# A change to a kernel

A Trainium2 kernel in Tile. Each change is traced through the code before it is run; then its result is given, and at the end why.

## The inputs

From the reference program:

~~~python
D_MODEL = 1024
BATCH = 1
SEQ = 256
DEPTH = 1
SB_HEADS = 8
SB_HEAD_DIM = 64
SB_WIDTH = SB_HEADS * SB_HEAD_DIM
DIFF_HEADS = 4
DIFF_HEAD_DIM = 64
DIFF_V_DIM = 2 * DIFF_HEAD_DIM
DIFF_QK_WIDTH = DIFF_HEADS * 2 * DIFF_HEAD_DIM
DIFF_V_WIDTH = DIFF_HEADS * DIFF_V_DIM
N_BRANCHES = 2
IN_WIDTH = 3 * SB_WIDTH + 2 * DIFF_QK_WIDTH + DIFF_V_WIDTH + N_BRANCHES * D_MODEL
Q_BLOCK = 128
N_EXPERTS = 32
TOP_K = 4
D_EXPERT = D_MODEL
SWIGLU_LIMIT = 7.0
SWIGLU_ALPHA = 1.702
RMS_EPS = 1e-6
N_MOD = 6
kernel_name = 'hybrid_sb_diffattn_moe_block'
_drawn_inputs = setup_inputs
def setup_inputs(seed: int = 0) -> dict:
    key = jax.random.key(seed)
    ks = jax.random.split(key, 24)
    D = D_MODEL
    L = DEPTH
    def nrm(k, shape, std):
        return jax.random.normal(k, shape, jnp.float32) * std
    return {
        'x': nrm(ks[0], (BATCH, SEQ, D), 1.0),
        'c': nrm(ks[1], (BATCH, D), 1.0),
        'w_mod': nrm(ks[2], (L, D, N_MOD * D), 0.5 * D ** -0.5),
        'b_mod': nrm(ks[3], (L, N_MOD * D), 0.01),
        'g_pre_mix': 1.0 + nrm(ks[4], (L, D), 0.05),
        'g_post_mix': 1.0 + nrm(ks[5], (L, D), 0.05),
        'w_in': nrm(ks[6], (L, D, IN_WIDTH), D ** -0.5),
        'lambda_q1': nrm(ks[7], (L, DIFF_HEAD_DIM), 0.1),
        'lambda_k1': nrm(ks[8], (L, DIFF_HEAD_DIM), 0.1),
        'lambda_q2': nrm(ks[9], (L, DIFF_HEAD_DIM), 0.1),
        'lambda_k2': nrm(ks[10], (L, DIFF_HEAD_DIM), 0.1),
        'g_subln': 1.0 + nrm(ks[11], (L, DIFF_V_DIM), 0.05),
        'w_branch_sb': nrm(ks[12], (L, SB_WIDTH, D), SB_WIDTH ** -0.5),
        'w_branch_diff': nrm(ks[13], (L, DIFF_V_WIDTH, D), DIFF_V_WIDTH ** -0.5),
        'w_out': nrm(ks[14], (L, D, D), D ** -0.5),
        'g_pre_ffn': 1.0 + nrm(ks[15], (L, D), 0.05),
        'g_post_ffn': 1.0 + nrm(ks[16], (L, D), 0.05),
        'w_router': nrm(ks[17], (L, D, N_EXPERTS), D ** -0.5),
        'b_router': nrm(ks[18], (L, N_EXPERTS), 0.01),
        'w_gate_up': nrm(ks[19], (L, N_EXPERTS, D, 2 * D_EXPERT), D ** -0.5),
        'b_gate_up': nrm(ks[20], (L, N_EXPERTS, 2 * D_EXPERT), 0.01),
        'w_down': nrm(ks[21], (L, N_EXPERTS, D_EXPERT, D), D_EXPERT ** -0.5),
        'b_down': nrm(ks[22], (L, N_EXPERTS, D), 0.01),
    }
def setup_inputs(seed=0):
    import zlib
    import numpy as np
    out = dict(_drawn_inputs(seed))
    spreads = {}
    factors = {'lambda_k1': 200.0,
     'lambda_q2': 8.0,
     'lambda_k2': 8.0,
     'g_post_ffn': 4.062,
     'b_router': 2.814,
     'b_gate_up': 8.0,
     'b_down': 8.0,
     'lambda_q1': 64.0}
    for name, (base, spread) in spreads.items():
        noise = np.random.default_rng([zlib.crc32(name.encode()), seed]).standard_normal(out[name].shape)
        drawn = base * np.exp(spread * noise) if base else spread * noise
        out[name] = __import__('jax').numpy.asarray(drawn.astype(out[name].dtype))
    for name, factor in factors.items():
        out[name] = (out[name] * factor).astype(out[name].dtype)
    return out
~~~

## The kernel

This version passes the check below. Parts that the changes do not touch are left out, as marked.

~~~python
from contextlib import ExitStack
import concourse.bass as bass
import concourse.tile as tile
from concourse import mybir
from concourse._compat import with_exitstack
FT = mybir.dt.float32
FR = mybir.dt.float32r
I32 = mybir.dt.int32
U32 = mybir.dt.uint32
AF = mybir.ActivationFunctionType
OP = mybir.AluOpType
AX = mybir.AxisListType
PSUM = bass.MemoryType.PSUM
D = 1024
S = 256
NK = D // 128
E = 32
TOPK = 4
EPS = 1e-6
LAM_INIT = 0.2
N_SPLIT = 2
EXP_LN = "natural_log_exp_and_others"
N_LATE = 6
CHUNKS = ((64, 32), (96, 32), (128, 64), (192, 64))
class Slots:
    def __init__(self, nc):
        self.nc = nc
        self.items = []
        self.queue = {}
        self.gone = set()
        self.pools = {}
        self.tiles = {}
        self.parts = {}
        self.halves = {}
        self.issued = 0
    def occupant(self, name, slot):
        self.queue.setdefault(slot, []).append(name)
    def add(self, src, shape, slot, pieces=1):
        self.items.append((src, shape, slot, pieces))
        self.occupant(len(self.items) - 1, slot)
        return len(self.items) - 1
    def ready(self, name, slot):
        q = self.queue[slot]
        at = q.index(name)
        return slot in self.pools and all(o in self.gone for o in q[:at])
    def pump(self):
        while self.issued < len(self.items):
# ... lines 48 to 50 left out
            t = self.pools[slot].tile([128] + list(shape), FT, name=f"w{slot}", tag=f"w{slot}")
            if not isinstance(src, list):
                src = [src[:, i * shape[0] // pieces:(i + 1) * shape[0] // pieces] for i in range(pieces)]
            n = shape[0] // len(src)
            parts = [(t[:, i * n:(i + 1) * n], part) for i, part in enumerate(src)]
            self.tiles[self.issued] = t
            self.parts[self.issued] = parts
            now = parts[:len(parts) // 2] if self.issued in self.halves else parts
            for i, at in self.halves.items():
                if at == self.issued:
                    now = now + self.parts[i][len(self.parts[i]) // 2:]
            for dst, part in now:
                self.nc.sync.dma_start(dst, part)
            self.issued += 1
    def again(self, i, slot):
        src, shape, _, _ = self.items[i]
        self.tiles[i] = self.pools[slot].tile([128] + list(shape), FT, name=f"w{slot}", tag=f"w{slot}")
        self.nc.sync.dma_start(self.tiles[i], src)
    def data(self, name, slot, shape, dt=FT):
        assert self.ready(name, slot), name
        return self.pools[slot].tile(shape, dt, name=name, tag=f"w{slot}")
    def done(self, *names):
        self.gone.update(names)
        self.pump()
    def get(self, i):
        return self.tiles[i]
@with_exitstack
def hybrid_layer(ctx: ExitStack, tc: tile.TileContext, x, c, w_mod, b_mod, g_pre_mix, g_post_mix,
# ... lines 79 to 82 left out
    mm = nc.tensor.matmul
    W = Slots(nc)
    def rows_of(src, q, n):
        return src[q * n * 128:(q + 1) * n * 128].rearrange("(k p) f -> p k f", p=128)
    def pairs_of(src, q, n):
        return src[q * n * 128:(q + 1) * n * 128].rearrange("(p k) f -> p k f", k=n)
    def mod_item(g, q, slot, pieces=1):
        c0, width = MODS[g]
        n = 4096 // width
        i_mod.setdefault(g, []).append(W.add(rows_of(w_mod[0, :, c0:c0 + width], q, n), (n, width), slot, pieces))
    def win_item(g, slot, pieces=1):
        i_win.append(W.add(w_in[0, :, g * 512:(g + 1) * 512].rearrange("(k p) f -> p k f", p=128), (8, 512), slot,
                           pieces))
    MODS = {"g": (2048, 1024), "h": (3072, 1024), "s": (4096, 1024), "f": (5120, 1024)}
# ... lines 97 to 109 left out
    W.halves = {i: i_mod["a", 1][0] for i in i_win}
# ... lines 111 to 115 left out
    for name, slot in (("sb", 4), ("df", 5), ("gt", 6), ("yT", 7)):
# ... lines 117 to 122 left out
    def moe_slot():
        return order[(len(W.items) - i_moe) % len(order)]
    i_gu, i_dn = {}, {}
# ... lines 126 to 131 left out
    early = ctx.enter_context(tc.tile_pool(name="early", bufs=1))
    for slot in range(8):
        W.pools[slot] = early
    keep = ctx.enter_context(tc.tile_pool(name="keep", bufs=1))
    small = ctx.enter_context(tc.tile_pool(name="small", bufs=2))
    nc.scalar.preload_act_table_set(EXP_LN)
    first = W.data("y1", 6, [128, 3, D])
    rows = first[:89, 2, 0:128]
    tokens = ExitStack()
    xt = tokens.enter_context(tc.tile_pool(name="tokens", bufs=1, side="right")).tile([128, 2, D], FT, name="xt")
    r0 = 0
    cuts = {}
    for name, src in (("c", c), ("b_mod", b_mod), ("g_pre_mix", g_pre_mix), ("g_post_mix", g_post_mix),
                      ("g_pre_ffn", g_pre_ffn), ("g_post_ffn", g_post_ffn), ("g_subln", g_subln)):
# ... lines 146 to 155 left out
    def feature(k, base=0):
        at = base + k // 2 * 256 + k % 2
        return slice(at, at + 255, 2)
    ident = keep.tile([128, 128], FT, name="ident")
# ... lines 160 to 162 left out
    ones = keep.tile([128, 128], FT, name="ones")
    nc.vector.memset(ones, 1.0)
    eps = keep.tile([128, 1], FT, name="eps")
    nc.vector.memset(eps, EPS)
    iota = keep.tile([128, S], FT, name="iota")
    nc.gpsimd.iota(iota, pattern=[[1, S]], base=1, channel_multiplier=0, allow_small_or_imprecise_dtypes=True)
    cols = keep.tile([128, 89], FT, name="cols")
    modc = keep.tile([128, 48], FT, name="modc")
    af = keep.tile([128, NK], FT, name="af")
    bcol = keep.tile([128, E * 16], FT, name="bcol")
    br = keep.tile([128, E], FT, name="br")
    nc.gpsimd.dma_start(br, bass.AP(tensor=b_router.tensor, offset=b_router.offset, ap=[[0, 128], [1, E]]))
    ggf = keep.tile([128, NK], FT, name="ggf")
    comb = keep.tile([128, 2, E], FT, name="comb")
    rank = keep.tile([128, 2, E], FT, name="rank")
    cnt = keep.tile([1, 2, E + 1], I32, name="cnt")
    rs = keep.tile([128, 2], FT, name="rs")
    m8 = keep.tile([128, 2, 8], FT, name="m8")
    oh = keep.tile([128, 2, TOPK, E], FT, name="oh")
    msk = keep.tile([128, 2, E], FT, name="msk")
    def col(name, n=NK):
        return cols[:, cuts[name]:cuts[name] + n]
    state_act = {}
    def rstd_of(ssum, n, name, w=1, more=None, out=None):
        r = small.tile([128, w], FT, name=name + "_r") if out is None else out
        bias = eps
        if more is not None:
            bias = small.tile([128, 1], FT, name="rb")
            nc.scalar.activation(bias, more, AF.Identity, bias=eps, scale=1.0 / n)
        nc.scalar.activation(r, ssum, AF.Ln, bias=bias, scale=1.0 / n)
        state_act["exp"] = nc.scalar.activation(r, r, AF.Exp, scale=-0.5)
        return r
    class Mod:
        def __init__(self, g, psp, sbp, mtag, ptag, stag):
            self.g, self.psp, self.sbp, self.ptag, self.stag = g, psp, sbp, ptag, stag
            self.c0, self.width = MODS[g]
            self.w = self.width // 4
            self.ps = psp.tile([128, self.w], FT, name="ps_mod", tag=mtag)
        def step(self, q):
            n = 4096 // self.width
            wt = W.get(i_mod[self.g][q])
            for kk in range(n):
                k = q * n + kk
                for s in range(4):
                    state_act["step"] = mm(self.ps[32 * s:32 * s + 32, :], cact[:, k, :],
                                           wt[:, kk, self.w * s:self.w * (s + 1)],
                                           start=(k == 0), stop=(k == NK - 1), skip_group_check=True)
            W.done(i_mod[self.g][q])
        def spread(self, k):
            wt = W.get(i_mod[self.g][k // 4])[:, k % 4, :]
            if k == 0:
                self.acc = self.sbp.tile([128, self.width], FT, name="mod_acc", tag="macc", bufs=1)
                nc.vector.tensor_scalar(self.acc, wt, sg[:, k:k + 1], None, op0=OP.mult)
            else:
                nc.vector.scalar_tensor_tensor(self.acc, wt, sg[:, k:k + 1], self.acc, op0=OP.mult, op1=OP.add)
            if k % 4 == 3:
                W.done(i_mod[self.g][k // 4])
        def gather_spread(self):
            for s in range(4):
                mm(self.ps[32 * s:32 * s + 32, :], ones[:, :32], self.acc[:, self.w * s:self.w * (s + 1)],
                   start=True, stop=True, skip_group_check=True)
            self.finish()
        def finish(self):
            rw = self.sbp.tile([128, self.w], FT, name="mod_rows", tag=self.stag)
            nc.vector.tensor_copy(rw, self.ps)
            nj = self.w // 128
            pt = self.psp.tile([128, nj, 128], FT, name="ps_modt", tag=self.ptag)
# ... lines 230 to 238 left out
    def mod(m):
        return modc[:, 8 * m:8 * m + 8]
    def bcast_row(dst, colt, psp, ptag, copy=nc.vector.tensor_copy):
        for h in range(2):
            pb = psp.tile([128, 4, 128], FT, name="ps_bc", tag=ptag)
            for j in range(4):
                k = 4 * h + j
                nc.tensor.transpose(pb[:, j, :], colt[:, k:k + 1].to_broadcast([128, 128]), ident)
            copy(dst[h], pb.rearrange("p a b -> p (a b)"))
    hx = ctx.enter_context(tc.tile_pool(name="hx", bufs=1))
    left = ExitStack()
    mq = left.enter_context(tc.tile_pool(name="mixl", bufs=1))
    dram = ctx.enter_context(tc.tile_pool(name="dram", bufs=1, space=bass.MemoryType.DRAM))
    x1_far = dram.tile([128, 2, D], FT, name="x1_far")
    def late_slot(slot):
        W.pools[slot] = ctx.enter_context(tc.tile_pool(name=f"late{slot}", bufs=1))
        W.pump()
    def close_left():
        left.close()
        late_slot(8)
    with tc.tile_pool(name="mix", bufs=1, side="right") as mp, \
            tc.tile_pool(name="work", bufs=3, side="right") as wk, \
            tc.tile_pool(name="psp", bufs=3, space=PSUM) as psp, tc.tile_pool(name="psa", bufs=4, space=PSUM) as psa, \
            tc.tile_pool(name="psm", bufs=1, space=PSUM) as psm:
        def proj_ps(shape, name):
            return psp.tile(shape, FT, name=name, tag="p")
        def att_ps(shape, name):
            return psa.tile(shape, FT, name=name, tag="a")
        def wk3(shape, name, dt=FT):
            return wk.tile(shape, dt, name=name, tag="tc", bufs=3)
        cact = mp.tile([128, NK, 32], FT, name="cact")
        wra = mp.tile([128, NK, E], FT, name="wra")
        cst = mp.tile([128, E], FT, name="cst")
        sumi = mp.tile([128, E], FT, name="sumi")
        nc.vector.tensor_reduce(sumi, ident.rearrange("p (s e) -> p e s", e=E), AX.X, OP.add)
        wr = mp.tile([128, NK, E], FT, name="wr")
        nc.gpsimd.dma_start(wr.rearrange("p (q k) e -> p q (k e)", k=2),
                            w_router[0].rearrange("(q p k) e -> p q (k e)", p=128, k=2))
        nuinc = mp.tile([128, 128], FT, name="nuinc")
# ... lines 278 to 280 left out
        ustr = mp.tile([128, 128], FT, name="ustr")
        nc.gpsimd.tensor_tensor(ustr, ones, nuinc, op=OP.add)
        nones = mp.tile([128, 128], FT, name="nones")
        nc.vector.memset(nones, -1.0)
        dist = mp.tile([128, 384], FT, name="dist")
# ... lines 286 to 292 left out
        lv = mp.tile([128, 4, 64], FT, name="lv")
        for i, src in enumerate((lambda_q1, lambda_k1, lambda_q2, lambda_k2)):
            nc.gpsimd.dma_start(lv[:, i, :], bass.AP(tensor=src.tensor, offset=src.offset, ap=[[0, 128], [1, 64]]))
        y1 = first[:, 0:2, :]
        for t in range(2):
            ss = small.tile([128, 1], FT, name="ss")
# ... lines 299 to 309 left out
        pc = psm.tile([128, 128], FT, name="ps_c", tag="m")
        nc.tensor.transpose(pc[:, :89], rows, ident[:89, :89])
        nc.vector.tensor_copy(cols, pc[:, :89])
        pc2 = psm.tile([128, 2, 12], FT, name="ps_c2", tag="m")
        for j in range(2):
            nc.tensor.transpose(pc2[:, j, :], rows2[:, j:j + 255:2], ident[:12, :12])
        for i, n, at in ((0, 8, cuts["b_mod"] + 24), (8, 4, cuts["g_pre_ffn"])):
            nc.vector.tensor_copy(cols[:, at:at + 2 * n].rearrange("p (s j) -> p j s", j=2), pc2[:, :, i:i + n])
        W.done("y1")
        sg = mp.tile([128, NK], FT, name="sg")
# ... lines 320 to 324 left out
        am = mp.tile([128, NK], FT, name="am")
        hT = hx.tile([128, 2, NK, S], FR, name="hT", tag="hT")
        def mod_half(g, half):
            m = Mod((g, half), psm, wk, "m", "m", "tc")
            m.step(0)
            m.finish()
        def make_h(half):
            ks = slice(4 * half, 4 * half + 4)
            nc.vector.scalar_tensor_tensor(am[:, ks], mod(1)[:, ks], 1.0, col("g_pre_mix")[:, ks], op0=OP.add,
                                           op1=OP.mult)
            for k in range(4 * half, 4 * half + 4):
                hx = wk3([128, S], "hx")
                nc.scalar.activation(hx, pys[k // 2][:, k % 2, :], AF.Identity, bias=mod(0)[:, k:k + 1],
                                     scale=am[:, k:k + 1])
                nc.vector.tensor_copy(hT[:, 0, k, :], hx)
                state_act["h"] = nc.vector.tensor_tensor(hT[:, 1, k, :], hx, hT[:, 0, k, :].bitcast(FT),
                                                         op=OP.subtract)
        def split(w):
            hi = mq.tile(list(w.shape), FR, name="whi", tag="wh", bufs=N_SPLIT)
            lo = mq.tile(list(w.shape), FR, name="wlo", tag="wl", bufs=N_SPLIT)
            nc.scalar.copy(hi, w)
            nc.vector.tensor_tensor(lo, w, hi.bitcast(FT), op=OP.subtract)
            return hi, lo
        def passes(w_pair, x_pair):
            return ((w_pair[0], x_pair[0]), (w_pair[0], x_pair[1]), (w_pair[1], x_pair[0]))
# ... lines 350 to 373 left out
        def next_quarter():
            split_ahead(N_SPLIT)
            return ready.pop(0)
# ... lines 377 to 404 left out
        def to(dst, scale=None):
            def evac(f0, ps):
                if f0:
                    nc.vector.tensor_scalar(dst[:, f0:f0 + 2, :], ps, scale or 1.0, None, op0=OP.mult)
                else:
                    nc.scalar.activation(dst[:, f0:f0 + 2, :], ps, AF.Copy, scale=scale or 1.0)
            return evac
# ... lines 412 to 433 left out
        def diagonal(t):
            dg = t.rearrange("p (a b) -> p a b", b=128)[:, 0:3:2, :]
            nc.gpsimd.affine_select(out=dg, in_=dg, pattern=[[0, 2], [1, 128]], compare_op=OP.is_gt, fill=0.0,
                                    base=0, channel_multiplier=-1)
        def sb_z(hp):
# ... lines 439 to 446 left out
            for s in range(2):
                ab = wk.tile([128, 384], FT, name="ab", tag="ta", bufs=4)
# ... lines 449 to 451 left out
                rm = wk.tile([128, 384], FT, name="rm", tag="tb", bufs=2)
# ... lines 453 to 456 left out
        def sb_c(hp):
            pzs, rms = sbt[hp]
            aTs = []
            for pz, rm in zip(pzs, rms):
                mm(pz, nuinc, rm, start=False, stop=False, skip_group_check=True)
                mm(pz[:, 128:256], nones, rm[:, 256:384], start=False, stop=True, skip_group_check=True)
                aT = wk3([128, 384], "aT")
                nc.scalar.activation(aT, pz, AF.Exp)
                diagonal(aT)
                aTs.append(aT)
            sbt[hp] = aTs
# ... lines 468 to 481 left out
        lp = mp.tile([128, 2, 64], FT, name="lp")
        ls = mp.tile([128, 2], FT, name="ls")
        lam = mp.tile([128, 1], FT, name="lam")
        gsub = mp.tile([128, 1], FT, name="gsub")
        def find_lambda():
            with tc.issue_after(state_act["h"].ins):
                nc.vector.tensor_tensor(lp, lv[:, 0:4:2, :], lv[:, 1:4:2, :], op=OP.mult)
            nc.vector.tensor_reduce(ls, lp, AX.X, OP.add)
            nc.scalar.activation(ls, ls, AF.Exp)
            nc.vector.tensor_tensor(lam, ls[:, 0:1], ls[:, 1:2], op=OP.subtract)
            nc.vector.tensor_scalar(lam, lam, LAM_INIT, None, op0=OP.add)
            nc.vector.tensor_scalar(gsub, col("g_subln", 1), 1.0 - LAM_INIT, None, op0=OP.mult)
        dft = {}
        cut = (slice(0, 128), slice(128, 384))
        def df_z(h):
            qd, kd, _ = data["df"]
            slope = 2.0 ** (-2.0 * (h + 1))
            mx = small.tile([128, 2, 2], FT, name="mx")
            sm = small.tile([128, 2, 2], FT, name="sm")
# ... lines 501 to 506 left out
            for s in range(2):
                z = wk.tile([128, 384], FT, name="z", tag="ta", bufs=4)
# ... lines 509 to 522 left out
        def df_o(h):
# ... lines 524 to 528 left out
            wT = wk.tile([128, 384], FT, name="wT", tag="tb", bufs=2)
# ... lines 530 to 536 left out
            sd = small.tile([128, 2], FT, name="sd")
# ... lines 538 to 545 left out
        def df_t(h):
            od = dft[h]
            yd = data["yd"]
            pt = att_ps([128, S], "ps_ot")
            for qb in range(2):
                nc.tensor.transpose(pt[:, qb * 128:(qb + 1) * 128], od[:, qb, :], ident)
            nc.scalar.activation(yd[0][:, h, :], pt, AF.Copy, scale=gsub)
            nc.vector.scalar_tensor_tensor(yd[1][:, h, :], pt, gsub, yd[0][:, h, :].bitcast(FT), op0=OP.mult,
                                           op1=OP.subtract)
        mods = {}
        def mod_step(g, k):
            if k == 0:
                mods[g] = Mod(g, psm, wk, "m", "m", "tc")
            mods[g].spread(k)
        def mod_part(g, q):
            if q == 0:
                mods[g] = Mod(g, psm, wk, "m", "m", "tc")
            mods[g].step(q)
            if q == 1:
                mods[g].finish()
        def mod_end(g):
            mods[g].gather_spread()
        def preload_exp_ln():
            nc.scalar.preload_act_table_set(EXP_LN)
        after = {}
# ... lines 571 to 576 left out
        before = {0: ((mod_half, "c", 0), (mod_half, "a", 0), (make_h, 0)), 2: ((mod_half, "c", 1),),
                  3: ((mod_half, "a", 1),), 4: ((make_h, 1),)}
# ... lines 579 to 593 left out
        gtm = [wk.tile([128, 512], FT, name="gtm", tag="ta", bufs=4) for _ in range(2)]
        ggm = mp.tile([128, NK], FT, name="ggm")
# ... lines 596 to 610 left out
        mg = hx.tile([128, 2, NK, S], FR, name="mg", tag="hT")
# ... lines 612 to 630 left out
        pr = psm.tile([128, 2, E], FT, name="ps_r", tag="m")
        def out_unit(k2, h):
            if k2 == 0:
                for t in range(2):
                    pso[t, h] = att_ps([128, 512], "ps_out")
            wp = next_quarter()
            for t in range(2):
                for kk in range(2):
                    k = 2 * k2 + kk
                    for i, (w, a) in enumerate(passes(wp, (0, 1))):
                        mm(pso[t, h], mg[:, a, k, t * 128:(t + 1) * 128], w[:, kk, :],
                           start=(k == 0 and i == 0), stop=(k == NK - 1 and i == 2), skip_group_check=True)
        ss1 = small.tile([128, 2, 2], FT, name="ss1")
        ss2 = small.tile([128, 2, 2], FT, name="ss2")
        def out_half(t, h):
            if h == 0 and t:
                both = wk.tile([128, 2, 512], FT, name="tm2", tag="macc", bufs=1)
                tms[t, 0], tms[t, 1] = both[:, 0, :], both[:, 1, :]
            elif not t:
                tms[t, h] = wk.tile([128, 512], FT, name="tm", tag="ta", bufs=4)
            sq = wk3([128, 512], "sq")
            nc.scalar.activation(sq, pso[t, h], AF.Square, accum_out=ss1[:, h, t:t + 1])
            nc.vector.tensor_tensor(tms[t, h], pso[t, h], gtm[h], op=OP.mult)
        ro = [None, None]
        def new_x(t, h):
            hs = slice(h * 512, (h + 1) * 512)
            nc.vector.scalar_tensor_tensor(xt[:, t, hs], tms[t, h], ro[t], xt[:, t, hs], op0=OP.mult,
                                           op1=OP.add)
            nc.scalar.activation(pso[t, h], xt[:, t, hs], AF.Square, accum_out=ss2[:, h, t:t + 1])
        def route_T(t, h):
            px = proj_ps([128, 4, 128], "ps_x1")
            for j in range(4):
                k = 4 * h + j
                nc.tensor.transpose(px[:, j, :], xt[:, t, feature(k)], ident)
            xTs[t, h] = wk3([128, 4, 128], "xT")
            if h:
                nc.scalar.copy(xTs[t, h], px)
            else:
                nc.vector.tensor_copy(xTs[t, h], px)
        def route_mm(t, h):
            if h == 0:
                pqs[t] = att_ps([128, 128], "ps_q")
            for s in range(4):
                mm(pqs[t][32 * s:32 * s + 32, :], wra[:, 4 * h + s, :], xTs[t, h][:, s, :], start=(h == 0),
                   stop=(h == 1), skip_group_check=True)
        def route_top(t):
# ... lines 677 to 680 left out
            lg = small.tile([128, E], FT, name="lg")
            nc.vector.scalar_tensor_tensor(lg, pl, rs[:, t:t + 1], cst, op0=OP.mult, op1=OP.add)
            ix = small.tile([128, 8], U32, name="ix")
            nc.vector.max(m8[:, t, :], lg)
            nc.vector.max_index(ix, m8[:, t, :], lg)
            ixf = small.tile([128, TOPK], FT, name="ixf")
# ... lines 687 to 690 left out
        def route_rank(t):
            mm(pr[:, t, :], ustr, msk[:, t, :], start=(t == 0), stop=True)
            if t == 0:
                mm(pr[:, 1, :], ones, msk[:, 0, :], start=True, stop=False)
            nc.vector.scalar_tensor_tensor(rank[:, t, :], pr[:, t, :], 1.0, msk[:, t, :], op0=OP.add, op1=OP.mult)
# ... lines 696 to 712 left out
        xn = hx.tile([128, 2, 2, D], FR, name="xn", tag="hT")
# ... lines 714 to 716 left out
        for t in range(2):
            for h in range(2):
                hs = slice(h * 512, (h + 1) * 512)
                whole = wk.tile([128, 512], FT, name="whole", tag="ta", bufs=4)
                nc.scalar.activation(whole, xt[:, t, hs], AF.Copy, scale=rs[:, t:t + 1])
                nc.scalar.copy(xn[:, t, 0, hs], whole)
                nc.gpsimd.tensor_tensor(xn[:, t, 1, hs], whole, xn[:, t, 0, hs].bitcast(FT), op=OP.subtract)
        for t in range(2):
            route_top(t)
# ... lines 726 to 729 left out
    mk = ctx.enter_context(tc.tile_pool(name="moe", bufs=1, side="right"))
    wk = ctx.enter_context(tc.tile_pool(name="ework", bufs=1, side="right"))
    aov = mk.tile([128, 256], FT, name="aov")
    aov_far = dram.tile([128, 1280], FT, name="aov_far")
    rp = mk
    bd = wk.tile([2 * E, 512], FT, name="bd", tag="guo")
    for h in range(2):
        nc.gpsimd.dma_start(bd[h * E:(h + 1) * E, :], b_down[0, :, h * 512:(h + 1) * 512])
    psy = ctx.enter_context(tc.tile_pool(name="psy", bufs=1, space=PSUM))
    pst = ctx.enter_context(tc.tile_pool(name="pst", bufs=2, space=PSUM))
    yps = [[psy.tile([128, 512], FT, name=f"y{t}{h}") for h in range(2)] for t in range(2)]
    def counts_and_weights():
        pn = pst.tile([1, E], FT, name="ps_n", tag="t")
        for t in range(2):
            mm(pn, ones[:, 0:1], msk[:, t, :], start=(t == 0), stop=(t == 1))
        cf = rp.tile([1, E + 2], FT, name="cf")
        nc.vector.memset(cf, 0.0)
        nc.vector.tensor_copy(cf[:, 1:E + 1], pn)
        nc.vector.tensor_copy(cnt[:, 0, :], cf[:, 1:E + 2])
        nc.vector.tensor_reduce(cf[:, E + 1:E + 2], cf[:, 1:1 + N_LATE], AX.X, OP.max)
        nc.vector.memset(cf[:, 1:1 + N_LATE], 0.0)
        nc.vector.tensor_tensor(cnt[:, 1, :], cf[:, 0:E + 1], cf[:, 1:E + 2], op=OP.max)
        pw = rp.tile([128, 2, TOPK], FT, name="pw")
        ng = rp.tile([128, 2], FT, name="ng")
        nc.vector.tensor_scalar(ng, m8[:, :, 0], -1.0, None, op0=OP.mult)
        sm4 = rp.tile([128, 2], FT, name="sm4")
        for t in range(2):
            nc.scalar.activation(pw[:, t, :], m8[:, t, :TOPK], AF.Exp, bias=ng[:, t:t + 1], accum_out=sm4[:, t:t + 1])
        nc.vector.reciprocal(sm4, sm4)
        nc.vector.tensor_tensor(pw, pw, sm4[:, :, None].to_broadcast([128, 2, TOPK]), op=OP.mult)
        for t in range(2):
            nc.vector.tensor_tensor(oh[:, t], oh[:, t], pw[:, t, :, None].to_broadcast([128, TOPK, E]), op=OP.mult)
            nc.vector.tensor_reduce(comb[:, t, :], oh[:, t].rearrange("p j e -> p e j"), AX.X, OP.add)
    psg = ctx.enter_context(tc.tile_pool(name="psg", bufs=1, space=PSUM))
    def modulated(dst, src, k):
        if k % 2:
            nc.scalar.activation(dst, src, AF.Identity, bias=bf[:, k:k + 1], scale=af[:, k:k + 1])
        else:
            nc.vector.tensor_scalar(dst, src, af[:, k:k + 1], bf[:, k:k + 1], op0=OP.mult, op1=OP.add)
    def gather(experts, s0, C, tag, between=None):
        n = len(experts)
        e0 = experts[0]
        p = wk.tile([128, 2, n, C], FR, name="p", tag="p")
        for t in range(2):
            nc.vector.tensor_tensor(p[:, t], iota[:, None, s0:s0 + C].to_broadcast([128, n, C]),
                                    rank[:, t, e0:e0 + n, None].to_broadcast([128, n, C]), op=OP.is_equal)
        xe = wk.tile([128, NK, n, C], FT, name="xe", tag=tag)
        w = 2 if n * C > 128 or between else 4
        for k0 in range(0, NK, w):
            px = pst.tile([128, w, n * C], FT, name="ps_x", tag="t")
            for j in range(w):
                for t in range(2):
                    for a in range(2):
                        mm(px[:, j, :], xn[:, t, a, feature(k0 + j)], p[:, t].rearrange("p a b -> p (a b)"),
                           start=(t == 0 and a == 0), stop=(t == 1 and a == 1))
            for j in range(w):
                k = k0 + j
                modulated(xe[:, k].rearrange("p a b -> p (a b)"), px[:, j, :], k)
            if between and k0:
                between(xe, range(k0 - w, k0))
        return xe
    def scatter_rows(e, s0, tag, C):
        n = 128 // C
        pw = wk.tile([128, 2, n, C], FT, name="pwt", tag="pwt")
        for t in range(2):
            nc.vector.tensor_scalar(pw[:, t], iota[:, None, s0:s0 + C].to_broadcast([128, n, C]),
                                    rank[:, t, e:e + 1], comb[:, t, e:e + 1], op0=OP.is_equal, op1=OP.mult)
        pp = pst.tile([128, S], FT, name="ps_s", tag="t")
        for t in range(2):
            nc.tensor.transpose(pp[:, t * 128:(t + 1) * 128], pw[:, t].rearrange("p a b -> p (a b)"), ident)
        st = wk.tile([128, S], FT, name="st_e", tag=tag)
        nc.scalar.copy(st, pp)
        return st
    def gu_banks(n=2):
        return [psg.tile([128, 512], FT, name="ps_g", tag=f"g{b}") for b in range(n)]
    def up_mm(e, C, xe, release=False, pg=None, ks=range(NK)):
        n = 128 // C
        nb = 4 // n
        if pg is None:
            pg = gu_banks(nb)
        for k in ks:
            wt = W.get(i_gu[e][k // 2])
            for b in range(nb):
                for s in range(n):
                    c0 = s * nb * 512 + b * 512
                    mm(pg[b][s * C:(s + 1) * C, :], xe[:, k, :], wt[:, k % 2, c0:c0 + 512],
                       start=(k == 0), stop=(k == NK - 1), skip_group_check=True)
            if release and k % 2:
                W.done(i_gu[e][k // 2])
        return pg
    def up_out(pg, b, tag, bufs):
        gu = wk.tile([128, 512], FT, name="gu", tag=tag, bufs=bufs)
        if b % 2:
            nc.vector.tensor_copy(gu, pg[b])
        else:
            nc.scalar.copy(gu, pg[b])
        return gu
    def up_act(e, C, b, gu, act):
        pt = pst.tile([128, 4, 128], FT, name="ps_t", tag="t")
        for j in range(4):
            nc.tensor.transpose(pt[:, j, :], gu[:, j:j + 509:4], ident)
        gate = wk.tile([128, 4, 64], FT, name="gate", tag="gate")
        up = wk.tile([128, 4, 64], FT, name="up", tag="up")
        sig = act[:, 4 * b:4 * b + 4, :]
        for m, dst in enumerate((gate, up)):
            b0 = e * 16 + 8 * m
            if C == 64:
                nc.vector.tensor_tensor(dst, pt[:, :, 64 * m:64 * m + 64],
                                        bcol[:, b0 + 4 * b:b0 + 4 * b + 4, None].to_broadcast([128, 4, 64]),
                                        op=OP.add)
            else:
                bias = bcol[:, b0:b0 + 8].rearrange("p (s j) -> p j s", j=4)
                nc.vector.tensor_tensor(dst.rearrange("p j (s c) -> p j s c", c=C),
                                        pt[:, :, 64 * m:64 * m + 64].rearrange("p j (s c) -> p j s c", c=C),
                                        bias[:, :, :, None].to_broadcast([128, 4, 2, C]), op=OP.add)
        nc.vector.tensor_scalar(gate, gate, 7.0, None, op0=OP.min)
        nc.scalar.activation(sig, gate, AF.Sigmoid, scale=1.702)
        nc.vector.tensor_scalar(up, up, 7.0, -7.0, op0=OP.min, op1=OP.max)
        nc.vector.scalar_tensor_tensor(up, up, 1.0, gate, op0=OP.add, op1=OP.mult)
        nc.vector.tensor_tensor(sig, sig, up, op=OP.mult)
    def down_32(e, act, tag):
        pd = pst.tile([128, 512], FT, name="ps_d", tag="t")
        for k in range(NK):
            wt = W.get(i_dn[e][k // 4])
            a = act[:, k % 4, (k // 4) * 32:(k // 4) * 32 + 32]
            for h in range(2):
                c0 = 64 * h + 32 * (k % 2)
                mm(pd[c0:c0 + 32, :], a, wt[:, k % 4, h * 512:(h + 1) * 512], start=(k < 2), stop=(k >= NK - 2),
                   skip_group_check=True)
        dn = wk.tile([128, 512], FT, name="dn", tag=tag)
        nc.vector.tensor_copy(dn, pd)
        return dn
    def down_mm(e, C, act, first=0, release=False):
        nj = C // 8
        if e == E - 1 and first:
            pds = gu_banks()
        else:
            pds = [pst.tile([128, 512], FT, name="ps_d", tag="t")] * 2
        for k in range(NK):
            wt = W.get(i_dn[e][k // 4])
            a = act[:, k % nj, (k // nj) * C:(k // nj) * C + C]
            for h in range(2):
                p0 = 64 * (h ^ first)
                mm(pds[h][p0:p0 + C, :], a, wt[:, k % 4, h * 512:(h + 1) * 512],
                   start=(k == 0), stop=(k == NK - 1), skip_group_check=True)
            if release and k % 4 == 3:
                W.done(i_dn[e][k // 4])
        return pds
    def down_64(e, act):
        dn = wk.tile([128, 512], FT, name="dn", tag="guo")
        nc.vector.tensor_copy(dn, down_mm(e, 64, act)[0])
        return dn
    def down(e, release=False):
        pds = down_mm(e, 64, acts[e], e % 2, release)
        if e % 2 == 0:
            dns[e // 2] = wk.tile([128, 2, 2, 512], FR, name="dn2", tag="dn")
        for h in range(2):
            rows = slice(64 * (h ^ (e % 2)), 64 * (h ^ (e % 2)) + 64)
            hi, lo = (dns[e // 2][rows, h, a, :] for a in range(2))
            weight = wsl[e // 2][rows, h:h + 1]
            state_act["down"] = nc.scalar.activation(hi, pds[h][rows, :], AF.Copy, scale=weight)
            nc.vector.scalar_tensor_tensor(lo, pds[h][rows, :], weight, hi.bitcast(FT), op0=OP.mult, op1=OP.subtract)
    def scatter_pair(e):
        pw = wk.tile([128, 2, 3, 64], FT, name="pw2", tag="pwt")
        for t in range(2):
            for i in range(3):
                nc.vector.tensor_scalar(pw[:, t, i], iota[:, 0:64], rank[:, t, e + i % 2:e + i % 2 + 1],
                                        comb[:, t, e + i % 2:e + i % 2 + 1], op0=OP.is_equal, op1=OP.mult)
        pp = pst.tile([128, 2, S], FT, name="ps_s", tag="t")
        for h in range(2):
            for t in range(2):
                nc.tensor.transpose(pp[:, h, t * 128:(t + 1) * 128],
                                    pw[:, t, h:h + 2].rearrange("p a b -> p (a b)"), ident)
        sts[e // 2] = wk.tile([128, 2, S], FR, name="st2", tag="st_e")
        wsl[e // 2] = wk.tile([128, 2], FT, name="wsl", tag="wsl", bufs=2)
        nc.vector.tensor_reduce(wsl[e // 2], pp, AX.X, OP.add)
        nc.vector.tensor_scalar(sts[e // 2], pp, 0.0, None, op0=OP.is_gt)
    def add_pair(p, first=False):
        for t in range(2):
            for h in range(2):
                for a in range(2):
                    mm(yps[t][h], sts[p][:, h, t * 128:(t + 1) * 128], dns[p][:, h, a, :],
                       start=(first and a == 0), stop=False, skip_group_check=True)
    def more_scatter(e, i, a):
        s0, C = CHUNKS[i]
        st = scatter_rows(e, s0, "so", C)
        scatter(down_64(e, a) if C == 64 else down_32(e, a, "guo"), st)
    def scatter(dn, st):
        for t in range(2):
            for h in range(2):
                mm(yps[t][h], st[64 * h:64 * h + 64, t * 128:(t + 1) * 128], dn[64 * h:64 * h + 64, :],
                   start=False, stop=False, skip_group_check=True)
    def scatter_bias():
        c2 = wk.tile([128, 2, 2, E], FT, name="c2", tag="pwt")
        nc.vector.tensor_copy(c2, comb[:, :, None, :].to_broadcast([128, 2, 2, E]))
        pct = pst.tile([2 * E, S], FT, name="ps_ct", tag="t")
        for t in range(2):
            nc.tensor.transpose(pct[:, t * 128:(t + 1) * 128], c2[:, t].rearrange("p a e -> p (a e)"), ident)
        ct = wk.tile([2 * E, S], FT, name="ct", tag="so")
        nc.vector.tensor_copy(ct, pct)
        for t in range(2):
            for h in range(2):
                mm(yps[t][h], ct[h * E:(h + 1) * E, t * 128:(t + 1) * 128], bd[h * E:(h + 1) * E, :], start=False,
                   stop=False, skip_group_check=True)
    def chunk_act(i, write):
        s0, C = CHUNKS[i]
        if i == 0:
            return aov.rearrange("p (j m) -> p j m", m=64), None
        a = wk.tile([128, C // 8, 64], FT, name="ao", tag="xo")
        far = aov_far[:, (s0 - 96) * 8:(s0 - 96 + C) * 8].rearrange("p (j m) -> p j m", m=64)
        if not write:
            nc.scalar.dma_start(a, far)
        return a, far
    def more_down(e, i, count):
        s0, C = CHUNKS[i]
        with tc.If(count > s0):
            more_scatter(e, i, chunk_act(i, False)[0])
            if i + 1 < len(CHUNKS):
                more_down(e, i + 1, count)
    def more_up(e, i, count):
        s0, C = CHUNKS[i]
        with tc.If(count > s0):
            xo = gather([e], s0, C, "xo")[:, :, 0, :]
            pg = up_mm(e, C, xo)
            a, far = chunk_act(i, True)
            for b in range(C // 32):
                up_act(e, C, b, up_out(pg, b, "guo", 1), a)
            if far is not None:
                nc.scalar.dma_start(far, a)
            if i + 1 < len(CHUNKS):
                more_up(e, i + 1, count)
    def all_more(e, i, count):
        s0, C = CHUNKS[i]
        with tc.If(count > s0):
            if i == 0:
                for q in range(4):
                    W.again(i_gu[e][q], redo_slots[q])
                for q in range(2):
                    W.again(i_dn[e][q], redo_slots[4 + q])
            pg = up_mm(e, C, gather([e], s0, C, "xo")[:, :, 0, :])
            a = wk.tile([128, C // 8, 64], FT, name="ao", tag="xo")
            for b in range(C // 32):
                up_act(e, C, b, up_out(pg, b, "guo", 1), a)
            more_scatter(e, i, a)
            if i + 1 < len(CHUNKS):
                all_more(e, i + 1, count)
    def load_count(i, j):
        return nc.values_load(cnt[0:1, i, j:j + 1], min_val=0, max_val=S)
    redo_slots = [W.items[k][2] for k in i_gu[E - 1] + i_dn[E - 3]]
    quads, gus, acts, sts, wsl, dns = {}, {}, {}, {}, {}, {}
    def gather_quad(j, between=None):
        quads[j // 4] = gather([j, j + 1, j + 2, j + 3], 0, 64, "xe", between)
    def activate(j):
        acts[j] = wk.tile([128, 8, 64], FT, name="act", tag="act", bufs=2)
        for b in range(2):
            up_act(j, 64, b, gus[j][b], acts[j])
    for j in range(E):
        if j % 2 and j >= 3:
            add_pair((j - 3) // 2, j == 3)
        if j == 3:
            scatter_bias()
        if j == 0:
            pg = gu_banks()
            gather_quad(0, lambda xe, ks: up_mm(0, 64, xe[:, :, 0, :], True, pg, ks))
        elif j % 4 == 0:
            gather_quad(j)
        if j:
            activate(j - 1)
        xe = quads[j // 4][:, :, j % 4, :]
        pg = up_mm(j, 64, xe, j < N_LATE) if j else up_mm(0, 64, xe, True, pg, range(NK - 2, NK))
        gus[j] = [up_out(pg, b, "gu", 2) for b in range(2)]
        if j == 0:
            counts_and_weights()
        elif j % 2:
            scatter_pair(j - 1)
        if j >= N_LATE:
            with tc.If(load_count(1, j) > 64):
                if j > N_LATE:
                    more_down(j - 1, 0, load_count(0, j - 1))
                more_up(j, 0, load_count(0, j))
                if j == E - 1:
                    more_down(j, 0, load_count(0, j))
            W.done(*i_gu[j])
        if 0 < j < E - 1:
            down(j - 1, True)
    with tc.If(load_count(1, E) > 64):
        for e in range(N_LATE):
            all_more(e, 0, load_count(0, e))
    activate(E - 1)
    down(E - 2)
    gtf = wk.tile([128, 2, 512], FT, name="gtf", tag="xe")
    bcast_row([gtf[:, h, :] for h in range(2)], ggf, pst, "t", nc.scalar.copy)
    with tc.issue_after(state_act["down"].ins):
        nc.scalar.preload_act_table_set(EXP_LN)
    down(E - 1)
    add_pair((E - 1) // 2)
    x1 = W.pools[redo_slots[4]].tile([128, 2, D], FT, name="x1", tag=f"w{redo_slots[4]}")
    nc.sync.dma_start(x1, x1_far)
    for t in range(2):
        ss = small.tile([128, 2], FT, name="sso")
        tmp, sq = (W.pools[i].tile([128, 2, 512], FT, name="fin", tag=f"w{i}") for i in redo_slots[2 * t:2 * t + 2])
# ... lines 1031 to 1039 left out
_INS = ['x', 'c', 'w_mod', 'b_mod', 'g_pre_mix', 'g_post_mix', 'w_in', 'lambda_q1', 'lambda_k1', 'lambda_q2',
        'lambda_k2', 'g_subln', 'w_branch_sb', 'w_branch_diff', 'w_out', 'g_pre_ffn', 'g_post_ffn', 'w_router',
        'b_router', 'w_gate_up', 'b_gate_up', 'w_down', 'b_down']
_OUTS = [((1, S, D), 'float32')]
def kernel(**inputs):
# ... lines 1045 to 1051 left out
    for name in _INS:
        a = _np.ascontiguousarray(inputs[name])
        arrays[f"in_{name}_dram"] = a
        args.append(nc.dram_tensor(f"in_{name}_dram", a.shape, _mybir.dt.from_np(a.dtype), kind="ExternalInput").ap())
    for i, (shape, dtype) in enumerate(_OUTS):
        dt = _mybir.dt.from_np(_np.dtype(dtype))
        args.append(nc.dram_tensor(f"out_{i}_dram", shape, dt, kind="ExternalOutput").ap())
# ... lines 1059 to 1064 left out
~~~

## The check

Each version is built for the chip and then run in the instruction-level simulator with its race detector on. The run must end, and the outputs must be finite and agree with the reference within bounds. A version can fail by a data race, a semaphore race, a deadlock, NaN or inf, wrong values, a read of memory that it has not written, or a refusal by the build. The simulator fills memory that was never written with NaN and refuses most reads of bytes that still belong to an earlier tile. Tile gives a tile its slot at its first write; tiles of one tag take their slots in the order in which the code first writes them, while other ready work may be reordered; a deadlock over slots is found when the kernel is built.

## Change 1, to the kernel above

~~~diff
--- before.py
+++ after.py
@@ -20,7 +20,7 @@
 LAM_INIT = 0.2
 N_SPLIT = 2
 EXP_LN = "natural_log_exp_and_others"
-N_LATE = 6
+ENGINES = [mybir.EngineType.PE, mybir.EngineType.Activation, mybir.EngineType.DVE, mybir.EngineType.Pool]
 CHUNKS = ((64, 32), (96, 32), (128, 64), (192, 64))
 class Slots:
     def __init__(self, nc):
@@ -62,10 +62,6 @@
             for dst, part in now:
                 self.nc.sync.dma_start(dst, part)
             self.issued += 1
-    def again(self, i, slot):
-        src, shape, _, _ = self.items[i]
-        self.tiles[i] = self.pools[slot].tile([128] + list(shape), FT, name=f"w{slot}", tag=f"w{slot}")
-        self.nc.sync.dma_start(self.tiles[i], src)
     def data(self, name, slot, shape, dt=FT):
         assert self.ready(name, slot), name
         return self.pools[slot].tile(shape, dt, name=name, tag=f"w{slot}")
@@ -175,7 +171,7 @@
     ggf = keep.tile([128, NK], FT, name="ggf")
     comb = keep.tile([128, 2, E], FT, name="comb")
     rank = keep.tile([128, 2, E], FT, name="rank")
-    cnt = keep.tile([1, 2, E + 1], I32, name="cnt")
+    arm = keep.tile([1, E + 1], I32, name="arm")
     rs = keep.tile([128, 2], FT, name="rs")
     m8 = keep.tile([128, 2, 8], FT, name="m8")
     oh = keep.tile([128, 2, TOPK, E], FT, name="oh")
@@ -730,25 +726,28 @@
     mk = ctx.enter_context(tc.tile_pool(name="moe", bufs=1, side="right"))
     wk = ctx.enter_context(tc.tile_pool(name="ework", bufs=1, side="right"))
     aov = mk.tile([128, 256], FT, name="aov")
+    nc.gpsimd.memset(aov, 0.0)
     aov_far = dram.tile([128, 1280], FT, name="aov_far")
     rp = mk
-    bd = wk.tile([2 * E, 512], FT, name="bd", tag="guo")
+    bd = wk.tile([2 * E, 512], FT, name="bd", tag="st_e")
     for h in range(2):
         nc.gpsimd.dma_start(bd[h * E:(h + 1) * E, :], b_down[0, :, h * 512:(h + 1) * 512])
     psy = ctx.enter_context(tc.tile_pool(name="psy", bufs=1, space=PSUM))
     pst = ctx.enter_context(tc.tile_pool(name="pst", bufs=2, space=PSUM))
     yps = [[psy.tile([128, 512], FT, name=f"y{t}{h}") for h in range(2)] for t in range(2)]
-    def counts_and_weights():
+    def counts():
         pn = pst.tile([1, E], FT, name="ps_n", tag="t")
         for t in range(2):
             mm(pn, ones[:, 0:1], msk[:, t, :], start=(t == 0), stop=(t == 1))
-        cf = rp.tile([1, E + 2], FT, name="cf")
+        cf = wk.tile([1, 2, E + 2], FT, name="cf", tag="so")
+        cm = wk.tile([1, 2, E + 1], FT, name="cm", tag="pwt")
         nc.vector.memset(cf, 0.0)
-        nc.vector.tensor_copy(cf[:, 1:E + 1], pn)
-        nc.vector.tensor_copy(cnt[:, 0, :], cf[:, 1:E + 2])
-        nc.vector.tensor_reduce(cf[:, E + 1:E + 2], cf[:, 1:1 + N_LATE], AX.X, OP.max)
-        nc.vector.memset(cf[:, 1:1 + N_LATE], 0.0)
-        nc.vector.tensor_tensor(cnt[:, 1, :], cf[:, 0:E + 1], cf[:, 1:E + 2], op=OP.max)
+        nc.vector.tensor_scalar(cf[:, 0, 1:E + 1], pn, 64.0, None, op0=OP.is_gt)
+        nc.vector.tensor_scalar(cf[:, 1, 1:E + 1], pn, 96.0, 3.0, op0=OP.is_gt, op1=OP.mult)
+        nc.vector.scalar_tensor_tensor(cm[:, 0, :], cf[:, 0, 0:E + 1], 2.0, cf[:, 0, 1:E + 2], op0=OP.mult, op1=OP.add)
+        nc.vector.tensor_tensor(cm[:, 1, :], cf[:, 1, 0:E + 1], cf[:, 1, 1:E + 2], op=OP.max)
+        nc.vector.tensor_tensor(arm, cm[:, 0, :], cm[:, 1, :], op=OP.max)
+    def weights():
         pw = rp.tile([128, 2, TOPK], FT, name="pw")
         ng = rp.tile([128, 2], FT, name="ng")
         nc.vector.tensor_scalar(ng, m8[:, :, 0], -1.0, None, op0=OP.mult)
@@ -769,7 +768,7 @@
     def gather(experts, s0, C, tag, between=None):
         n = len(experts)
         e0 = experts[0]
-        p = wk.tile([128, 2, n, C], FR, name="p", tag="p")
+        p = wk.tile([128, 2, n, C], FR, name="p", tag="p" if n > 1 else "pwt")
         for t in range(2):
             nc.vector.tensor_tensor(p[:, t], iota[:, None, s0:s0 + C].to_broadcast([128, n, C]),
                                     rank[:, t, e0:e0 + n, None].to_broadcast([128, n, C]), op=OP.is_equal)
@@ -879,7 +878,7 @@
         dn = wk.tile([128, 512], FT, name="dn", tag="guo")
         nc.vector.tensor_copy(dn, down_mm(e, 64, act)[0])
         return dn
-    def down(e, release=False):
+    def down(e, release=True):
         pds = down_mm(e, 64, acts[e], e % 2, release)
         if e % 2 == 0:
             dns[e // 2] = wk.tile([128, 2, 2, 512], FR, name="dn2", tag="dn")
@@ -904,12 +903,12 @@
         wsl[e // 2] = wk.tile([128, 2], FT, name="wsl", tag="wsl", bufs=2)
         nc.vector.tensor_reduce(wsl[e // 2], pp, AX.X, OP.add)
         nc.vector.tensor_scalar(sts[e // 2], pp, 0.0, None, op0=OP.is_gt)
-    def add_pair(p, first=False):
+    def add_pair(p):
         for t in range(2):
             for h in range(2):
                 for a in range(2):
                     mm(yps[t][h], sts[p][:, h, t * 128:(t + 1) * 128], dns[p][:, h, a, :],
-                       start=(first and a == 0), stop=False, skip_group_check=True)
+                       start=False, stop=False, skip_group_check=True)
     def more_scatter(e, i, a):
         s0, C = CHUNKS[i]
         st = scatter_rows(e, s0, "so", C)
@@ -929,7 +928,7 @@
         nc.vector.tensor_copy(ct, pct)
         for t in range(2):
             for h in range(2):
-                mm(yps[t][h], ct[h * E:(h + 1) * E, t * 128:(t + 1) * 128], bd[h * E:(h + 1) * E, :], start=False,
+                mm(yps[t][h], ct[h * E:(h + 1) * E, t * 128:(t + 1) * 128], bd[h * E:(h + 1) * E, :], start=True,
                    stop=False, skip_group_check=True)
     def chunk_act(i, write):
         s0, C = CHUNKS[i]
@@ -938,43 +937,37 @@
         a = wk.tile([128, C // 8, 64], FT, name="ao", tag="xo")
         far = aov_far[:, (s0 - 96) * 8:(s0 - 96 + C) * 8].rearrange("p (j m) -> p j m", m=64)
         if not write:
-            nc.scalar.dma_start(a, far)
+            nc.gpsimd.dma_start(a, far)
         return a, far
-    def more_down(e, i, count):
+    def more_down(e, i):
         s0, C = CHUNKS[i]
-        with tc.If(count > s0):
-            more_scatter(e, i, chunk_act(i, False)[0])
-            if i + 1 < len(CHUNKS):
-                more_down(e, i + 1, count)
-    def more_up(e, i, count):
+        a = chunk_act(i, False)[0]
+        st = scatter_rows(e, s0, "so", C)
+        scatter(down_64(e, a) if C == 64 else down_32(e, a, "guo"), st)
+    def more_up(e, i):
         s0, C = CHUNKS[i]
-        with tc.If(count > s0):
-            xo = gather([e], s0, C, "xo")[:, :, 0, :]
-            pg = up_mm(e, C, xo)
-            a, far = chunk_act(i, True)
-            for b in range(C // 32):
-                up_act(e, C, b, up_out(pg, b, "guo", 1), a)
-            if far is not None:
-                nc.scalar.dma_start(far, a)
-            if i + 1 < len(CHUNKS):
-                more_up(e, i + 1, count)
-    def all_more(e, i, count):
-        s0, C = CHUNKS[i]
-        with tc.If(count > s0):
-            if i == 0:
-                for q in range(4):
-                    W.again(i_gu[e][q], redo_slots[q])
-                for q in range(2):
-                    W.again(i_dn[e][q], redo_slots[4 + q])
-            pg = up_mm(e, C, gather([e], s0, C, "xo")[:, :, 0, :])
-            a = wk.tile([128, C // 8, 64], FT, name="ao", tag="xo")
-            for b in range(C // 32):
-                up_act(e, C, b, up_out(pg, b, "guo", 1), a)
-            more_scatter(e, i, a)
-            if i + 1 < len(CHUNKS):
-                all_more(e, i + 1, count)
-    def load_count(i, j):
-        return nc.values_load(cnt[0:1, i, j:j + 1], min_val=0, max_val=S)
+        xo = gather([e], s0, C, "xo")[:, :, 0, :]
+        pg = up_mm(e, C, xo)
+        a, far = chunk_act(i, True)
+        for b in range(C // 32):
+            up_act(e, C, b, up_out(pg, b, "guo", 1), a)
+        if far is not None:
+            nc.gpsimd.dma_start(far, a)
+    def more(j):
+        at = nc.values_load(arm[0:1, j:j + 1], engines=ENGINES, min_val=0, max_val=3)
+        with tc.If(at > 0):
+            with tc.If(at != 2):
+                if j < E:
+                    more_up(j, 0)
+            with tc.If(at > 1):
+                if j:
+                    more_down(j - 1, 0)
+            with tc.If(at > 2):
+                for i in range(1, len(CHUNKS)):
+                    if j:
+                        more_down(j - 1, i)
+                    if j < E:
+                        more_up(j, i)
     redo_slots = [W.items[k][2] for k in i_gu[E - 1] + i_dn[E - 3]]
     quads, gus, acts, sts, wsl, dns = {}, {}, {}, {}, {}, {}
     def gather_quad(j, between=None):
@@ -983,40 +976,37 @@
         acts[j] = wk.tile([128, 8, 64], FT, name="act", tag="act", bufs=2)
         for b in range(2):
             up_act(j, 64, b, gus[j][b], acts[j])
+    def first_up(xe, ks):
+        if ks[0] == 0:
+            more(0)
+            pgs[:] = gu_banks()
+        up_mm(0, 64, xe[:, :, 0, :], True, pgs, ks)
+    pgs = []
+    counts()
     for j in range(E):
+        if j:
+            activate(j - 1)
         if j % 2 and j >= 3:
-            add_pair((j - 3) // 2, j == 3)
-        if j == 3:
+            add_pair((j - 3) // 2)
+        if j == 1:
             scatter_bias()
         if j == 0:
-            pg = gu_banks()
-            gather_quad(0, lambda xe, ks: up_mm(0, 64, xe[:, :, 0, :], True, pg, ks))
+            gather_quad(0, first_up)
         elif j % 4 == 0:
             gather_quad(j)
         if j:
-            activate(j - 1)
+            more(j)
         xe = quads[j // 4][:, :, j % 4, :]
-        pg = up_mm(j, 64, xe, j < N_LATE) if j else up_mm(0, 64, xe, True, pg, range(NK - 2, NK))
+        pg = up_mm(j, 64, xe, True) if j else up_mm(0, 64, xe, True, pgs, range(NK - 2, NK))
         gus[j] = [up_out(pg, b, "gu", 2) for b in range(2)]
         if j == 0:
-            counts_and_weights()
+            weights()
         elif j % 2:
             scatter_pair(j - 1)
-        if j >= N_LATE:
-            with tc.If(load_count(1, j) > 64):
-                if j > N_LATE:
-                    more_down(j - 1, 0, load_count(0, j - 1))
-                more_up(j, 0, load_count(0, j))
-                if j == E - 1:
-                    more_down(j, 0, load_count(0, j))
-            W.done(*i_gu[j])
-        if 0 < j < E - 1:
-            down(j - 1, True)
-    with tc.If(load_count(1, E) > 64):
-        for e in range(N_LATE):
-            all_more(e, 0, load_count(0, e))
+        if j:
+            down(j - 1)
     activate(E - 1)
-    down(E - 2)
+    more(E)
     gtf = wk.tile([128, 2, 512], FT, name="gtf", tag="xe")
     bcast_row([gtf[:, h, :] for h in range(2)], ggf, pst, "t", nc.scalar.copy)
     with tc.issue_after(state_act["down"].ins):
~~~

### Trace

1. The diff, in order.
   - `N_LATE` goes and `ENGINES` (PE, Activation, DVE, Pool) comes. `Slots.again` goes.
   - `cnt` [1,2,33] becomes `arm` [1,33] int32.
   - `aov` gets a gpsimd memset. `bd` moves from tag `guo` to `st_e`.
   - `counts` puts `cf` in tag `so` and `cm` in `pwt`. `weights` is split off.
   - A one-expert `p` moves to `pwt`.
   - `add_pair` loses its start; `scatter_bias` gets `start=True` on the four `yps` banks.
   - The `aov_far` DMAs move from scalar to gpsimd.
   - `more(j)` replaces the guarded recursion, and `all_more` goes.
   - The loop order becomes: activate, add_pair, bias, gather, `more(j)`, up, scatter_pair, down(j-1). `more(E)` follows the loop.

2. `counts`. The memset zeroes all 68 values of `cf`, then columns 1..32 of both rows are written. Slices 0:33 and 1:34 stay inside 34 columns. Entry j is 2·over64(j-1)+over64(j), or 3 when either expert exceeds 96. Entry 0 sees cf[0]=0 and entry 32 sees cf[33]=0. The VectorE instructions that read `pn` have one PSUM input each, which is legal. The values 0 to 3 convert exactly to int32 and fit `max_val=3`.

3. Tags. `bd` takes 2048 bytes per partition and `st2` takes 2·256·4 = 2048, so `st_e` does not grow. `bd` is last read in `scatter_bias` at j=1; `st2` is first written in `scatter_pair(0)`, later in j=1. `cf` takes 272 bytes against 1024 for `st_e` rows in `so`. The one-expert `p` takes at most 512 against 1536 for `pw2`. At j=0 the order in `pwt` is `cm`, then `p` of `more(0)`, then `c2` at j=1, each with its last reader before the next writer. No cycle.

4. PSUM start flags. Could anything reach `yps` before the bias? `more(0)` calls only `more_up`, since `if j` is false. At j=1 `scatter_bias` runs before `more(1)`, whose `more_down(0, 0)` uses `start=False`. The bias matmuls cover all 128 partitions and 512 columns of each bank. The Trainium skill's PSUM page says a first matmul clears the bits of the bank over the written quadrants and overwrites, so later additions accumulate. `add_pair(0)` at j=3 is a plain addition. `comb` is ready, because `weights()` ends j=0.

5. Trip j=0. `gather_quad(0, first_up)` uses w=2, and the callback first comes at k0=2 with `range(0, 2)`. Then `more(0)` runs while all of `i_gu[0]` is unreleased. It takes `g0`/`g1` in its branches and evacuates them; `pgs[:] = gu_banks()` takes them afterwards. Both `px` tiles written so far have been read by `modulated`, so the two `t` slots can turn over. The last two k use `pgs`, filled in place.

6. A middle trip, j=9. `activate(8)` frees both `gu` tiles. `more(9)` may read `i_gu[9]` and `i_dn[8]`. The former are released in `up_mm(9, ..., True)` after it; the latter in `down(8)`, also after it. The slot loads in SP's queue therefore still follow these readers. For pairs: add_pair(3), `scatter_pair(8)`, then `down(8)` allocates `dn2`. The text pairs them by `(j - 3) // 2` = 3, so sts[3] and dns[3] (experts 6, 7) are consumed before pair 4 overwrites the tags.

7. The last trip. j=31: add_pair(14), `more(31)`, `scatter_pair(30)`, `down(30)`. After it come `activate(31)` and `more(32)`, reading `i_dn[31]`, and then `down(31)` releases it. `x1` and `fin` take slots of `i_dn[29]` and `i_gu[31]`, whose readers are traced already.

8. Skipped engine. Does a branch hold SP work, now that SP loads no value? `more_up` and `more_down` release nothing and start DMAs only through `nc.gpsimd`, which is in `ENGINES`. The other instructions are PE, Activation and DVE. gpsimd touches SBUF and DRAM only.

9. Order in `more`. For at=1, `more_up(j, 0)` writes `aov`. For at=2 in the next trip, `more_down(j-1, 0)` reads it with nothing in between. For at=3, `more_up(j, 0)` comes first and overwrites the single `aov`, and then `more_down(j-1, 0)` reads it. If expert j-1 has more than 64 tokens, its rows 65..96 get expert j's activations. That would be wrong values.

10. Same arm, further chunks. When 3 is first met at some j≥1, `more_down(j-1, 1)` loads `aov_far` before any `more_up(·, 1)` has run. No printed line fills it; only `aov` is zeroed. NaN from there times a zero weight is NaN. That read of never-written memory counts as G and would be met along with step 9.

11. Is at=3 taken? It needs an expert above 96 tokens, or two neighbouring experts above 64. The mean is 256·4/32 = 32. `b_router` has a spread of about 0.028. The shift common to all tokens gives per-expert offsets of roughly 0.3 against token logits near 1. One to three experts above 64 are plausible. Above 96 an offset near 0.85 is needed, which is rare, and neighbours above 64 need a coincidence. The arms 0, 1 and 2 suffice on most draws, but the draw cannot be settled on paper.

12. Builder questions. `tc.If(at != 2)` uses a comparison not used in the printed code before. At j=0 the `at > 1` body is empty, and at j=32 the `at != 2` body is. The Trainium skill does not say how either is treated; no printed line shows a refusal. Even if `at != 2` were always true, at=2 would fall into step 9's overwrite.

13. Balance. Slots, flags, releases and the arms 0 to 2 hold. The at=3 arm is faulty (G first when entered at j≥1, otherwise F), but is reached only by an uncommon routing. The riskiest access is the `aov` read in `more_down(j-1, 0)`. On at=2 it is closed by `with tc.If(at != 2)`, which skips the overwrite. The forecast is a pass, with real doubt over whether routing reaches arm 3.

Verdict before the run: it passes the check (chance of passing: 60 in 100).

### Result

The version passed the check.

## Why change 1 passed

A near version deadlocked:

~~~text
DeadlockException: Deadlock detected!
Tile w3_3161 (needed by I-3162, InstDMACopy from kernel.py::63) is waiting for a slot of tag 'w3' (without tag= or offset=, a tile's tag is its name) of pool 'early' (bufs=1); all of that tag's slots are held by w3_1905.
Tile w1_3182 (needed by I-3183, InstDMACopy from kernel.py::63) is waiting for a slot of tag 'w1' (without tag= or offset=, a tile's tag is its name) of pool 'early' (bufs=1); all of that tag's slots are held by w1_1907.
[cut]
~~~

From that version to this one (the hunks that bear on the fault; 2 others are left out):

~~~diff
--- before.py
+++ after.py
@@ -730,5 +730,5 @@
     aov_far = dram.tile([128, 1280], FT, name="aov_far")
     rp = mk
-    bd = wk.tile([2 * E, 512], FT, name="bd", tag="guo")
+    bd = wk.tile([2 * E, 512], FT, name="bd", tag="st_e")
     for h in range(2):
         nc.gpsimd.dma_start(bd[h * E:(h + 1) * E, :], b_down[0, :, h * 512:(h + 1) * 512])
@@ -769,5 +769,5 @@
         n = len(experts)
         e0 = experts[0]
-        p = wk.tile([128, 2, n, C], FR, name="p", tag="p")
+        p = wk.tile([128, 2, n, C], FR, name="p", tag="p" if n > 1 else "pwt")
         for t in range(2):
             nc.vector.tensor_tensor(p[:, t], iota[:, None, s0:s0 + C].to_broadcast([128, n, C]),
@@ -904,10 +904,10 @@
         nc.vector.tensor_reduce(wsl[e // 2], pp, AX.X, OP.add)
         nc.vector.tensor_scalar(sts[e // 2], pp, 0.0, None, op0=OP.is_gt)
-    def add_pair(p, first=False):
+    def add_pair(p):
         for t in range(2):
             for h in range(2):
                 for a in range(2):
                     mm(yps[t][h], sts[p][:, h, t * 128:(t + 1) * 128], dns[p][:, h, a, :],
-                       start=(first and a == 0), stop=False, skip_group_check=True)
+                       start=False, stop=False, skip_group_check=True)
     def more_scatter(e, i, a):
         s0, C = CHUNKS[i]
@@ -929,5 +929,5 @@
         for t in range(2):
             for h in range(2):
-                mm(yps[t][h], ct[h * E:(h + 1) * E, t * 128:(t + 1) * 128], bd[h * E:(h + 1) * E, :], start=False,
+                mm(yps[t][h], ct[h * E:(h + 1) * E, t * 128:(t + 1) * 128], bd[h * E:(h + 1) * E, :], start=True,
                    stop=False, skip_group_check=True)
     def chunk_act(i, write):
@@ -974,5 +980,7 @@
         if ks[0] == 0:
             more(0)
-        up_mm(0, 64, xe[:, :, 0, :], True, pg, ks)
+            pgs[:] = gu_banks()
+        up_mm(0, 64, xe[:, :, 0, :], True, pgs, ks)
+    pgs = []
     counts()
     for j in range(E):
@@ -980,9 +988,8 @@
             activate(j - 1)
         if j % 2 and j >= 3:
-            add_pair((j - 3) // 2, j == 3)
-        if j == 3:
+            add_pair((j - 3) // 2)
+        if j == 1:
             scatter_bias()
         if j == 0:
-            pg = gu_banks()
             gather_quad(0, first_up)
         elif j % 4 == 0:
~~~

The tightest place is `more(0)`, which `first_up` calls in the middle of `gather_quad(0)`. Its `more_up(0, ...)` needs one-buffer work slots while `i_gu[0]` is unreleased.

With `bd` in `guo`, the slot is filled by the early `b_down` load and kept until `scatter_bias()` at j=3. But `up_out(pg, b, "guo", 1)` in `more(0)` needs it earlier. With every `p` in tag `p`, the quad's `p` is still needed by the gather's later matmuls when the one-expert `p` asks for the slot. Either is a cycle.

Here `tag="st_e"` and `"p" if n > 1 else "pwt"` remove both. Bias at j=1 frees `st_e` before `scatter_pair(0)` writes `st2`. `start=True` moves with it, so the bias opens the `yps` banks and every `add_pair` accumulates.

The message names only `w3` and `w1`, held by `w3_1905` and `w1_1907`. Likely these are weight loads behind consumers stuck after `more(0)`; the rest of the message is cut, so whether it names `guo` or `p` is not shown. In the kernel before the change, extra chunks began at j=6, after the bias at j=3 and outside any quad gather. The deciding rule, a slot is given at first write and freed after the last reader, comes from the stated Tile behaviour and the code.

On a chip. No chip run of this version is shown, and a pass in the simulator leaves that open.

The trace in hindsight. The forecast was right. Step 3 decided it: `bd` is last read at j=1 before `st2`, and `pwt` runs `cm`, `p`, `c2`. It did not say what the old tags would have done, so the reason for the moves was only partly reached.

Steps 9 and 10 name faults that the passing version has: at 3, `more_up(j, 0)` overwrites `aov` before `more_down(j-1, 0)`, and `aov_far` can be read unwritten. The pass suggests that arm was likely not entered; its effect is not run. Step 11 rested on a guess about routing. The result settles step 12's doubt: the build accepts `at != 2` and the empty bodies.

To carry over. When conditional work moves earlier, into the middle of another routine, list every one-buffer tag it writes and find the last reader of that tag's current tile in code order. A reader that comes after the moved work and has to wait for it closes a cycle, even if the branch is rarely taken.
